# A change to a kernel

A Trainium2 kernel in raw Bass. Each change is traced through the code before it is run; then its result is given, and at the end why.

## The inputs

From the reference program:

~~~python
D_MODEL = 1024
BATCH = 1
SEQ = 512
DEPTH = 2
DEC_BATCH = 8
DEC_SEQ = 4
PAST_LEN = 4096
PAGE_SIZE = 128
N_A_LAYERS = DEPTH // 2
N_B_LAYERS = DEPTH - N_A_LAYERS
CONV_WIDTH = 31
D_FF = 4 * D_MODEL
N_HEADS = 8
QK_NOPE_DIM = 128
QK_ROPE_DIM = 64
V_HEAD_DIM = 128
Q_LORA = 768
KV_LORA = 256
ROPE_BASE = 10000.0
Q_BLOCK = 128
RMS_EPS = 1e-6
LN_EPS = 1e-5
ATTN_SCALE = (QK_NOPE_DIM + QK_ROPE_DIM) ** -0.5
kernel_name = 'yoco_conformer_conv_mla_decoder_step'
_drawn_inputs = setup_inputs
def setup_inputs(seed: int = 0) -> dict:
    key = jax.random.key(seed)
    ks = iter(jax.random.split(key, 40))
    f32 = jnp.float32
    n_pages = PAST_LEN // PAGE_SIZE
    n_used = DEC_BATCH * n_pages
    n_phys = (n_used * 5) // 4
    def nrm(shape, scale):
        return jax.random.normal(next(ks), shape, f32) * scale
    def gain(shape):
        return 1.0 + nrm(shape, 0.05)
    na, nbl = N_A_LAYERS, N_B_LAYERS
    d = D_MODEL
    page_table = jax.random.permutation(next(ks), n_phys)[:n_used].reshape(DEC_BATCH, n_pages).astype(jnp.int32)
    return {
        'x_prompt': nrm((BATCH, SEQ, d), 1.0),
        'x_sample': nrm((DEC_BATCH, DEC_SEQ, d), 1.0),
        'state_conv': nrm((na, DEC_BATCH, CONV_WIDTH - 1, d), 0.5),
        'cache_ckv': nrm((n_phys, PAGE_SIZE, KV_LORA), 1.0),
        'cache_kpe': nrm((n_phys, PAGE_SIZE, QK_ROPE_DIM), 1.0),
        'page_table': page_table,
        'g_mix': gain((DEPTH, d)),
        'g_ffn': gain((DEPTH, d)),
        'w_up': nrm((DEPTH, d, D_FF), d ** -0.5),
        'w_down': nrm((DEPTH, D_FF, d), 0.5 * D_FF ** -0.5),
        'w_pw1': nrm((na, d, 2 * d), d ** -0.5),
        'b_pw1': nrm((na, 2 * d), 0.02),
        'w_dw': nrm((na, CONV_WIDTH, d), CONV_WIDTH ** -0.5),
        'b_dw': nrm((na, d), 0.02),
        'g_cln': gain((na, d)),
        'b_cln': nrm((na, d), 0.02),
        'w_pw2': nrm((na, d, d), d ** -0.5),
        'b_pw2': nrm((na, d), 0.02),
        'g_kv_in': gain((d,)),
        'w_dkv': nrm((d, KV_LORA), d ** -0.5),
        'g_ckv': gain((KV_LORA,)),
        'w_kr': nrm((d, QK_ROPE_DIM), d ** -0.5),
        'w_uk': nrm((KV_LORA, N_HEADS, QK_NOPE_DIM), KV_LORA ** -0.5),
        'w_uv': nrm((KV_LORA, N_HEADS, V_HEAD_DIM), KV_LORA ** -0.5),
        'w_dq': nrm((nbl, d, Q_LORA), d ** -0.5),
        'g_q': gain((nbl, Q_LORA)),
        'w_uq': nrm((nbl, Q_LORA, N_HEADS * QK_NOPE_DIM), Q_LORA ** -0.5),
        'w_qr': nrm((nbl, Q_LORA, N_HEADS * QK_ROPE_DIM), Q_LORA ** -0.5),
        'w_o': nrm((nbl, N_HEADS * V_HEAD_DIM, d), (N_HEADS * V_HEAD_DIM) ** -0.5),
        'g_final': gain((d,)),
    }
def setup_inputs(seed=0):
    import zlib
    import numpy as np
    out = dict(_drawn_inputs(seed))
    spreads = {}
    factors = {'cache_ckv': 2.77,
     'cache_kpe': 5.254,
     'b_pw1': 2.716,
     'b_cln': 4.382,
     'b_pw2': 2.711,
     'g_q': 8.0}
    for name, (base, spread) in spreads.items():
        noise = np.random.default_rng([zlib.crc32(name.encode()), seed]).standard_normal(out[name].shape)
        drawn = base * np.exp(spread * noise) if base else spread * noise
        out[name] = __import__('jax').numpy.asarray(drawn.astype(out[name].dtype))
    for name, factor in factors.items():
        out[name] = (out[name] * factor).astype(out[name].dtype)
    return out
~~~

## The kernel

This version passes the check below. Parts that the changes do not touch are left out, as marked.

~~~python
from contextlib import ExitStack
import concourse.bass as bass
import numpy as np
from concourse import mybir
F32 = mybir.dt.float32
F32R = mybir.dt.float32r
I32 = mybir.dt.int32
ALU = mybir.AluOpType
ACT = mybir.ActivationFunctionType
AX = mybir.AxisListType
P = 128
D = 1024
DC = D // P
NP = 512
NB, NT = 8, 4
NS = NB * NT
T = NP + NS
HALF = T // 2
KH = DC // 2
# ... lines 20 to 26 left out
SB = 32
GROUPS = P // SB
# ... lines 29 to 36 left out
NH = 8
ROPE = 64
QL, KL = 768, 256
QC, KC = QL // P, KL // P
PAST, PAGE = 4096, 128
PAGES = PAST // PAGE
RPC = 8
# ... lines 44 to 51 stand in the diff
SPB = CPS // 2
# ... lines 53 to 58 stand in the diff
VEC, at = {}, 0
for name, n in (("g_mix0", DC), ("g_ffn0", DC), ("g_kv", DC), ("g_mix1", DC), ("g_ffn1", DC), ("g_final", DC),
                ("b_pw1", 2 * DC), ("b_dw", DC), ("g_cln", DC), ("b_cln", DC), ("b_pw2", DC), ("g_ckv", KC),
                ("g_q", QC), ("w_dw", DC * TAPS)):
    VEC[name] = at
    at += n
NVEC = at
CON, at = {}, 0
# ... lines 67 to 71 left out
    def __init__(self, eng, sem, lag=0, n=0):
        self.eng, self.sem, self.n = eng, sem, n - lag
# ... lines 74 to 80 left out
def plan():
# ... lines 82 to 113 left out
    def rotaries(n):
        units.append(Unit("qr", n, QC, block("qr", n, QC, P), 0))
        uq[0] = block("uq", 2 * n, QC, 2 * P)
# ... lines 117 to 135 left out
        x.after = None if held[x.place] is None else max(held[x.place:x.place + wide] + [units[u - 1].after or 0])
# ... lines 137 to 148 left out
def decoder_program(nc, xT, hist, vecs, diags, cons, rope_tab, rows0, page_table, cache_ckv, cache_kpe, w_pw1, w_pw2, w_up, w_down,
# ... lines 150 to 157 left out
    U_WO = at_u["wo", 0, 0]
# ... lines 159 to 165 left out
    with ExitStack() as ctx:
        def sb(name, shape, dt=F32, to=ctx):
            return to.enter_context(nc.sbuf_tensor(name, shape, dt))
        def sem(name):
            return ctx.enter_context(nc.semaphore(name))
        x = sb("x", [P, DC, T])
        shift_mem = ExitStack()
        shifted = sb("shifted", [P, SLOTS, GROUPS, SPAN], F32, shift_mem)
        shift_mem.close()
# ... lines 175 to 186 stand in the diff
        rows = sb("rows", [P, NB, CPS], I32)
        pt, r0 = sb("pt", [P, NB], I32), sb("r0", [P, CPS], I32)
        tap_mem = ExitStack()
        tap = sb("tap", [P, NB, NT, TAPS], F32, tap_mem)
        acc2 = sb("acc2", [P, T], F32, tap_mem)
        early_ones = sb("early_ones", [P, P], F32, tap_mem)
        tap_mem.close()
        wuv = sb("wuv", [P, KC, NH, P])
        ps = ctx.enter_context(nc.psum_tensor("ps", [P, 8, 512], F32))
# ... lines 196 to 233 left out
        smp_mem = ExitStack()
        nat0, kp0 = sb("nat0", [P, RPC * KL], F32, smp_mem), sb("kp0", [P, RPC * ROPE], F32, smp_mem)
        ss = sb("ss", [P, SK], F32, smp_mem)
        pts = sb("pts", [P, SETS, P], F32, smp_mem)
        pn = sb("pn", [NS, 2, P], F32, smp_mem)
        sn = sb("sn", [P, 2, NS], F32, smp_mem)
        fold_new = sb("fold_new", [P, SETS, NS], F32, smp_mem)
        fold_w = sb("fold_w", [P, 2, SPB, NS], F32, smp_mem)
        st, nmx = sb("st", [P, SETS, 2], F32, smp_mem), sb("nmx", [P, SETS], F32, smp_mem)
        stn, nmxn = sb("stn", [P, 2, 2], F32, smp_mem), sb("nmxn", [P, 2], F32, smp_mem)
        e_g = sb("e_g", [NS, SETS + 1, SPB, 2], F32, smp_mem)
        e_m, e_d = sb("e_m", [NS, 3], F32, smp_mem), sb("e_d", [NS, SETS + 1, SPB], F32, smp_mem)
        e_w, e_t = sb("e_w", [NS, SETS + 1, SPB], F32, smp_mem), sb("e_t", [NS, SETS + 1, SPB], F32, smp_mem)
# ... lines 247 to 257 stand in the diff
        last_mem = ExitStack()
        xh2, xl2 = sb("xh2", [P, DC, T], F32R, last_mem), sb("xl2", [P, DC, T], F32R, last_mem)
        yo = sb("yo", [P, DC, T], F32, last_mem)
        last_mem.close()
# ... lines 262 to 285 left out
        kcopy = sem("kcopy")
        vn_mm, k_hi, v_hi = sem("vn_mm"), sem("k_hi"), sem("v_hi")
        sc_mm, sc_max, pr_exp, pr_out = sem("sc_mm"), sem("sc_max"), sem("pr_exp"), sem("pr_out")
        pt_mm, pt_hi, pt_lo = sem("pt_mm"), sem("pt_hi"), sem("pt_lo")
# ... lines 290 to 296 stand in the diff
        n_mm, n_max, n_exp, n_pt, n_out = (sem(n) for n in ("n_mm", "n_max", "n_exp", "n_pt", "n_out"))
        zeros = sem("zeros")
        e_in, e_diff, e_exp, e_wn, e_fold, e_mm, e_out = (
            sem(n) for n in ("e_in", "e_diff", "e_exp", "e_wn", "e_fold", "e_mm", "e_out"))
# ... lines 301 to 304 left out
        ident = con[:, CON["ident"]:CON["ident"] + P]
# ... lines 306 to 308 left out
        ident32 = ident4[0:NS, :]
# ... lines 310 to 321 left out
            return sq[:, (SQUARES + i) % 2, PARTS[h]]
        def mask_prompt(i):
# ... lines 324 to 333 stand in the diff
        def bank_of(u):
            return 4 if u == 2 else 2 * (units[u].out % 2)
        def acc_of(u):
            return ps[:, bank_of(u):bank_of(u) + 2, 0:HALF]
        TA, TB = slice(0, HALF), slice(HALF, T)
# ... lines 339 to 342 left out
        wsum = wuv[:, :, :, :].rearrange("p c h m -> p (c h m)").rearrange("p (s k m) -> p s k m", s=4, k=KH)
        S1, S2, S3, S4 = range(4)
# ... lines 345 to 351 stand in the diff
        def pe_steps(c):
            return PE_TAPS // GROUPS if c < DC - 1 else STEPS
        def moved(c, s, g):
            n = NP + GROUPS * (pe_steps(c) - 1)
# ... lines 356 to 364 stand in the diff
        TGROUPS = [slice(0, 4 * P), slice(4 * P, 7 * P), slice(7 * P, 10 * P)]
        SBANK = [7, 6, 5, 4]
        RQ, RS, NSC_Q = rstd[:, 0:4], rstd[:, 4:4 + NS], rstd[:, 4 + NS:8 + NS]
        qns = acc[:, 0:NH * NS].rearrange("p (h s) -> p h s", s=NS)
        def weight(w, u):
            un = units[u]
            at = un.place * KH * P
# ... lines 372 to 395 left out
        def _(sp):
# ... lines 397 to 399 left out
            def load(n):
# ... lines 401 to 410 left out
                if name == "kr":
                    parts = [(j * ROPE, w_kr) for j in range(2)]
                elif name[:2] == "up":
                    parts = [(0, w_up[int(name[2])][:, i[0] * D + i[1] * P:i[0] * D + (i[1] + 2) * P])]
                elif name[:4] == "down":
                    parts = [(0, w_down[int(name[4])][i[0] * D:(i[0] + 1) * D, i[1] * P:(i[1] + 2) * P])]
                elif name == "dkv":
                    parts = [(0, w_dkv)]
                else:
                    w = dict(pw2=w_pw2, dq=w_dq, uq=w_uq, qr=w_qr, wo=w_o)[name]
                    parts = [(0, w[:, i * P:i * P + b["cols"]])]
# ... lines 422 to 434 left out
            def first_block(j):
                at = slice(units[j].col * DC, (units[j].col + P) * DC)
# ... lines 437 to 481 left out
        def _(pool):
            pf = nc.gpsimd
            def low(u):
                pool.wait_ge(w_hi, u + 1)
                pf.tensor_tensor(weight(wl, u), weight_raw(u), f32(weight(wh, u)), ALU.subtract).then_inc(w_lo, 1)
            def third_sum(layer, q):
# ... lines 488 to 492 left out
                pf.tensor_tensor(wsum[:, S3, :, :], a11, a21, ALU.subtract).then_inc(w_sum_pool, 1)
            def fourth_sum(layer, q):
                pool.wait_ge(w_sum_dve, 2 * (layer * PAIRS + q) + 2)
                a11, a12, a21, a22 = pair_raw(layer, q)
                pf.tensor_tensor(wsum[:, S4, :, :], a12, wsum[:, S2, :, :], ALU.subtract).then_inc(w_sum_pool, 1)
# ... lines 498 to 514 left out
            low(2)
            low(3)
# ... lines 517 to 524 stand in the diff
            pool.wait_ge(pool_at, CPS)
            for b in range(NB):
                pf.tensor_tensor(rows[:, b, :], rows[:, b, :], r0[:, :], ALU.add).then_inc(pool_at, 1)
# ... lines 528 to 531 left out
            for c in range(DC):
                pool.wait_ge(hi, DC + c + 1)
                pf.tensor_tensor(ml[:, c, :], v[:, c, :], f32(mh[:, c, :]), ALU.subtract).then_inc(lo, 1)
# ... lines 535 to 539 left out
            def gather(j):
                if j >= CB:
                    pool.wait_ge(ko_mm, 1 + (j - CB) // 2 + 1)
                at = rows[:, j // CPS, j % CPS:j % CPS + 1]
                pf.indirect_dma_start(latents(j), None, ck, bass.IndirectOffsetOnAxis(ap=at, axis=0)
                                      ).then_inc(c_in[j % CB], 16)
                pf.indirect_dma_start(rotaries(j), None, kk, bass.IndirectOffsetOnAxis(ap=at, axis=0)
                                      ).then_inc(c_in[j % CB], 16)
            for u in range(LD[0] + DC, U_WO):
                low(u)
                if u == UK[NH - 1]:
                    pool.wait_ge(pool_at, CPS + NB)
# ... lines 552 to 571 stand in the diff
        @block.scalar
        def _(act):
            af = nc.scalar
# ... lines 575 to 577 left out
            def load_roots():
                af.activation(eps[:, 2:3], eps[:, 0:1], ACT.Sqrt).then_inc(act_at, 1)
                own()
            def high(u):
# ... lines 582 to 595 left out
                af.activation(weight(wh, u), weight_raw(u), ACT.Copy).then_inc(w_hi, 1)
# ... lines 597 to 599 left out
            def split_hi(dst, a, scale=1.0):
                af.activation(dst, a, ACT.Copy, scale=scale).then_inc(hi, 1)
            nsq = [0]
            def square(a):
                lo_sq()
                af.activation(sq[:, nsq[0] % 2, :], a, ACT.Square).then_inc(sq_out, 1)
                nsq[0] += 1
            def root_of(dim, e=0, to=None):
                root_in()
                af.activation(halves(to or rstd[:, :]), SUMS, ACT.Sqrt, bias=eps[:, e:e + 1],
                              scale=1.0 / dim).then_inc(root, 1)
# ... lines 611 to 749 left out
            for part in (slice(0, 64), slice(64, P)):
                at = slice(0, 2) if part.start == 0 else slice(2, 4)
                split_hi(kr[part, at, :], kv[part, KC, 0:NP].unsqueeze(1).to_broadcast([64, 2, NP]))
            af.activation(k_new[:, :, :], kv[:, :, NP:T], ACT.Copy).then_inc(kcopy, 1)
# ... lines 754 to 759 left out
            def rotary_split(n):
                src_()
# ... lines 762 to 776 stand in the diff
                act.wait_ge(mm, PROJ[h] + 1)
                split_hi(halves(xh[:, QC + 1, :]), acc_of(PROJ[h]))
            def keys_high(h):
                ahead(UK[h])
                act.wait_ge(mm, UK[h] + 1)
                af.activation(knh[:, :], ps[:, 2 * (UK[h] % 2), :], ACT.Copy).then_inc(k_hi, 1)
            def values_high(n, a):
# ... lines 784 to 786 left out
                af.activation(vv[:, n % 2, 0, 2 * a:2 * a + 2, :].rearrange("p a b -> p (a b)"),
                              ps[:, 2 * (u % 2), :], ACT.Copy).then_inc(v_hi, 1)
            max_, pt_, pv_ = Seq(act, sc_max), Seq(act, pt_mm), Seq(act, pv_mm)
            def queries_s():
                act.wait_ge(qa_mm, 1)
# ... lines 792 to 803 stand in the diff
                    p = pr[:, POFF[i]:POFF[i] + P * (i + 1)]
                    af.activation(p, p, ACT.Exp, bias=stat[:, 0, i:i + 1], scale=-1.0,
                                  accum_out=stat[:, 1, i:i + 1]).then_inc(pr_exp, 1)
# ... lines 807 to 810 left out
            af.activation(v_new[:, :], ps[0:NS, 5, 0:KL], ACT.Copy).then_inc(kcopy, 1)
            root_in()
            af.activation(rstd[:, 0:4 + NS], ps[:, 6, 0:4 + NS], ACT.Sqrt, bias=eps[:, 0:1], scale=1.0 / QL).then_inc(root, 1)
# ... lines 814 to 818 left out
            for h in range(NH):
# ... lines 820 to 828 left out
                for g in range(3):
                    pt_()
                    af.activation(pth[:, TGROUPS[g]], ps[:, 4 + g, 0:TGROUPS[g].stop - TGROUPS[g].start], ACT.Copy).then_inc(pt_hi, 1)
                if h + 1 < NH:
                    if (h + 1) % 2 == 0:
                        rotary_split((h + 1) // 2)
                    keys_high(h + 1)
# ... lines 836 to 842 stand in the diff
                    rotary_samples((h + 1) // 2)
            def weights_out(b):
                act.wait_ge(e_diff, b + 1)
                af.activation(e_w[:, :, :], e_d[:, :, :], ACT.Exp, scale=SCALE).then_inc(e_exp, 1)
            def folded_out(b):
                act.wait_ge(e_mm, b + 1)
                af.activation(os_[:, :, :, NT * b:NT * b + NT].rearrange("p c h t -> p (c h) t"),
# ... lines 850 to 874 stand in the diff
            for c in range(DC):
                new_x(U_WO + c, xh2, "g_ffn1")
            mlp(1, "g_ffn1")
            for c in range(DC - 2):
# ... lines 879 to 882 left out
                af.activation(yo[:, c, :], x[:, c, :], ACT.Copy, scale=V("g_final", c)).then_inc(y_in, 1)
            def last_squared(i, h):
                act.wait_ge(last_in, 2 * h + i + 1)
                af.activation(last_square(i, h), x[:, DC - 2 + i, PARTS[h]], ACT.Square).then_inc(last_sq, 1)
            def last_scaled(i, h):
                c = DC - 2 + i
                af.activation(yo[:, c, PARTS[h]], x[:, c, PARTS[h]], ACT.Copy, scale=V("g_final", c)).then_inc(y_in, 1)
            def last_root(h):
                act.wait_ge(f_mm, 2 * h + 1)
                af.activation(t0[:, PART_ROOTS[h]], PART_SUMS[h], ACT.Sqrt, bias=eps[:, 0:1], scale=1.0 / D).then_inc(f_root, 1)
# ... lines 893 to 903 left out
        def _(dve):
# ... lines 905 to 907 left out
            def link(ins):
                ins.then_inc(dve_at, 1)
                own()
# ... lines 911 to 1092 left out
            def relu(dst, a, scale, sem_=None):
                ins = df.scalar_tensor_tensor(dst, a, 0.0, scale, ALU.max, ALU.mult)
# ... lines 1095 to 1204 left out
            for c in range(KC):
                df.scalar_tensor_tensor(kv[:, c, :], kv[:, c, :], V("g_ckv", c), rk[:, :], ALU.mult, ALU.mult).then_inc(src, 1)
# ... lines 1207 to 1220 left out
            def first_rotary():
                nrot[0] += 4
                dve.wait_ge(mm, QR[0] + 1)
                df.tensor_copy(halves(t0[:, :]), acc_of(QR[0])).then_inc(cos_out, 1)
# ... lines 1225 to 1227 left out
                df.tensor_tensor(t1[:, :], t1[:, :], sin, ALU.mult).then_inc(dve_at, 1)
                df.tensor_tensor(t0[:, :], t0[:, :], cos, ALU.mult).then_inc(dve_at, 1)
                own(2)
                df.tensor_tensor(t0[:, :], t0[:, :], t1[:, :], ALU.add).then_inc(src, 1)
                dve.wait_ge(src, FB * DC + 4)
            def query_scales():
                root_()
# ... lines 1235 to 1241 stand in the diff
                df.tensor_tensor(halves(t0[:, :]), acc_of(u), halves(cos), ALU.mult).then_inc(cos_out, 1)
                dve.wait_ge(rot, nrot[0])
                df.tensor_tensor(t1[:, :], t1[:, :], sin, ALU.mult).then_inc(freed, 1)
                dve.wait_ge(freed, units[u].done)
                dve.wait_ge(cos_out, n + 1)
                df.tensor_tensor(t0[:, :], t0[:, :], t1[:, :], ALU.add).then_inc(src, 1)
                dve.wait_ge(src, FB * DC + 4 + n)
            def rotary_split(n):
                hi_(2)
                nlo[0] += 2
                df.tensor_tensor(xh[64:P, QC, 0:NP], t0[0:64, 0:NP], f32(xh[0:64, QC, 0:NP]), ALU.subtract).then_inc(lo, 1)
                df.tensor_tensor(xl[0:64, QC, 0:NP], t0[64:P, 0:NP], f32(xl[64:P, QC, 0:NP]), ALU.subtract).then_inc(lo, 1)
            def rotary_samples(n):
                df.tensor_tensor(t0[:, NP:T], t0[:, NP:T], RS, ALU.mult).then_inc(rq_out, 1)
            def project(h):
# ... lines 1257 to 1259 left out
                df.tensor_tensor(qns[:, h, :], ps[:, 2 * (u % 2) + 1, HALF - NS:HALF], RS, ALU.mult).then_inc(freed, 1)
# ... lines 1261 to 1264 left out
            def values_low(n, a):
                vhi_()
# ... lines 1267 to 1278 stand in the diff
                for i in (3, 2, 1, 0):
                    sc_()
                    df.tensor_tensor_reduce(out=prob(i), in0=ps[:, SBANK[i], 0:P * (i + 1)], in1=mask_prompt(i), scale=NSC_Q[:, i:i + 1], scalar=BIG,
                                            op0=ALU.add, op1=ALU.min, accum_out=stat[:, 0, i:i + 1]).then_inc(sc_max, 1)
            def normed():
                exp_(4)
                link(df.reciprocal(stat[:, 2, :], stat[:, 1, :]))
                for i in (3, 2, 1, 0):
                    df.tensor_scalar(prob(i), prob(i), stat[:, 2, i:i + 1], None, ALU.mult).then_inc(pr_out, 1)
# ... lines 1288 to 1293 left out
            values_low(0, 1)
            rotary_samples(0)
# ... lines 1296 to 1301 stand in the diff
                    project(h + 1)
                for g in range(3):
# ... lines 1304 to 1306 left out
                if h + 1 < NH:
                    if (h + 1) % 2 == 0:
                        rotary_split((h + 1) // 2)
# ... lines 1310 to 1342 stand in the diff
                link(df.reciprocal(e_m[:, 2:3], e_m[:, 1:2]))
# ... lines 1344 to 1377 stand in the diff
                new_x(U_WO + c, xl2, xh2, "g_ffn1")
            mlp(1, FB * DC + 3 + NH // 2)
# ... lines 1380 to 1392 left out
            def outputs(h, cs):
                for c in cs:
                    df.tensor_tensor(yo[:, c, PARTS[h]], yo[:, c, PARTS[h]], PART_RSTD[h], ALU.mult).then_inc(y_out, 1)
# ... lines 1396 to 1409 left out
        def _(pe):
            tf = nc.tensor
# ... lines 1412 to 1522 left out
            for j in range(5):
                at = slice(0, P) if j < 4 else slice(P - NS, P)
# ... lines 1525 to 1606 left out
            def scores(h):
# ... lines 1608 to 1610 left out
                for i in (3, 2, 1, 0):
# ... lines 1612 to 1620 left out
                    tf.matmul(out, qr, kr[:, 2 - e, 0:n], start=False, stop=True).then_inc(sc_mm, 1)
            def turned(h):
                pe.wait_ge(pr_out, 4 * h + 4)
                for j in range(4):
                    for i in range(j, 4):
                        at = (3 * P if j == 3 else 0) + (i - j) * P
                        at = at - P if j == 3 else at
# ... lines 1628 to 1631 left out
            def outputs(h):
                pe.wait_ge(freed, units[UV[h // 2][1]].done)
                for j in range(4):
                    if j < 3:
                        pe.wait_ge(pt_lo, 3 * h + j + 1)
                    at = slice(TOFF[j], TOFF[j] + TW[j])
                    out = ps[:, 7, j * P:NP]
                    vh, vl = (vv[:, (h // 2) % 2, k, j, (h % 2) * P:(h % 2 + 1) * P] for k in range(2))
                    tf.matmul(out, vh, pth[:, at], start=(j == 0), stop=False)
                    tf.matmul(out, vh, ptl[:, at], start=False, stop=False)
                    m = tf.matmul(out, vl, pth[:, at], start=False, stop=(j == 3))
                m.then_inc(pv_mm, 1)
            def queries_s():
                pe.wait_ge(freed, units[PROJ[NH - 1]].done)
                for c in range(KC):
# ... lines 1647 to 1668 stand in the diff
            lo_(3)
            product(QR[0], xh, xl)
            for c in range(KC):
                m = tf.transpose(ps[0:NS, 5, c * P:(c + 1) * P], kv[:, c, NP:T], ident)
# ... lines 1673 to 1677 left out
            pe.wait_ge(kcopy, 2)
            for h in range(NH):
# ... lines 1680 to 1684 left out
                if h + 1 == NH:
                    queries_s()
                turned(h)
                if h + 1 < NH:
                    keys_product(h + 1)
# ... lines 1690 to 1707 stand in the diff
                        m = tf.matmul(ps[:, 4, n * NS:(n + 1) * NS], qs[:, c, SETS * n:SETS * (n + 1), :].rearrange("p a q -> p (a q)"),
                                      k_new[:, c, :], start=(c == 0), stop=(c == 2))
                m.then_inc(n_mm, 1)
# ... lines 1711 to 1722 stand in the diff
                pe.wait_ge(ko_out, 1 + SPB * (b + 1))
                out = FOLDED
                for c in range(KC):
                    cols = slice(c * P, (c + 1) * P)
                    for k in range(SPB):
                        tf.matmul(out[:, c * NS:(c + 1) * NS], oc[:, (SPB * b + k) % SETS, cols], fold_w[:, b % 2, k, :],
                                  start=(k == 0), stop=False)
                    m = tf.matmul(out[:, c * NS:(c + 1) * NS], onew[:, b // SETS, cols], fold_new[:, b % SETS, :], start=False, stop=True)
                m.then_inc(e_mm, 1)
            def probs_turned(i):
                pe.wait_ge(ks_exp, i + 1)
# ... lines 1734 to 1740 stand in the diff
                pe.wait_ge(ko_out, i + 1)
# ... lines 1742 to 1748 stand in the diff
                begin(u)
                hw, lw = weight(wh, u), weight(wl, u)
                for k in ks:
                    for n, (w, a) in enumerate(((hw, mh), (hw, ml), (lw, mh))):
                        tf.matmul(ps[:, 2 * (u % 2), 0:HALF], w[:, k, :], a[:, k, 0:HALF],
                                  start=(k == 0 and n == 0), stop=(k == DC - 1 and n == 2))
            def out_second(u):
                hw, lw = weight(wh, u), weight(wl, u)
                for k in range(DC):
                    for n, (w, a) in enumerate(((hw, mh), (hw, ml), (lw, mh))):
# ... lines 1759 to 1789 stand in the diff
                for k in range(KC):
                    m = tf.matmul(ps[:, 5, h * NS:(h + 1) * NS], wuv[:, k, h, :], os_[:, k, h, :], start=(k == 0), stop=(k == KC - 1))
            m.then_inc(s_mm, 1)
            out_first(U_WO + 1, range(DC))
# ... lines 1794 to 1814 left out
            def broadcast(h):
                pe.wait_ge(f_recip, h + 1)
                for i, j in enumerate(PART_BLOCKS[h]):
                    at = slice(0, P) if j < 4 else slice(P - NS, P)
# ... lines 1819 to 1836 left out
def kernel(x_prompt, x_sample, state_conv, cache_ckv, cache_kpe, page_table, g_mix, g_ffn, w_up, w_down,
# ... lines 1838 to 1856 left out
    cons = np.concatenate([np.eye(P), np.ones((P, P)),
                           np.zeros((P, NP - P)), tri, new, np.tile(np.eye(SB), (P // SB, 1))], 1).astype(np.float32)
# ... lines 1859 to 1889 left out
~~~

## The check

Each version is built for the chip and then run in the instruction-level simulator with its race detector on. The run must end, and the outputs must be finite and agree with the reference within bounds. A version can fail by a data race, a semaphore race, a deadlock, NaN or inf, wrong values, a read of memory that it has not written, or a refusal by the build. The simulator fills memory that was never written with NaN and refuses most reads of bytes that still belong to an earlier tile. The race detector takes semaphore waits and drains, with what follows from them, as order. Queue order serves between TensorE's matmuls and transposes, except in the row-tile case below; on another engine it does not order a compute instruction's write after an earlier compute instruction's read, whatever the distance. It also counts as data races, when nothing orders them, two engines on one PSUM bank and 32-partition quadrant, reads included; two matmuls from different row tiles of one tiling mode into one bank and quadrant; and two Pool instructions in which different Q7 cores both read or both write the same 16 partitions, the cores being counted from each operand's start partition. A wait on an engine's compute instruction covers its earlier compute instructions. Most reads of SBUF or PSUM bytes last written under another tensor's name are refused, padding included.

## Change 1, to the kernel above

~~~diff
--- before.py
+++ after.py
@@ -44,8 +44,9 @@
 CK = P * RPC
 CPS = PAST // CK
 NCH = NB * CPS
-CB = 7
-ORDER = (0, 2, 1, 3, 4, 5, 7, 6, 8, 9)
+CB = 6
+KT = 3
+QB = (KL + ROPE) // 32
 SETS = 4
 SK = CK // 2
 NSC = NCH // 2
@@ -53,6 +54,7 @@
 SMP_GAP = (DC * T - RPC * KL - RPC * ROPE - SK - SETS * P - 2 * P - 2 * NS - SETS * NS - 2 * SPB * NS
            - 2 * SETS - SETS - 4 - 2 - 2 * (SETS + 1) * SPB - 3 - 4 * (SETS + 1) * SPB)
 SCALE = float((P + ROPE) ** -0.5)
+KT_GAP = (2 * DC * T + NH * KL) - (DC * T + 2 * RPC * (KL + ROPE) + SETS * KL)
 BIG, MASKED = 3.0e38, 1.0e35
 RMS_EPS, LN_EPS = 1e-6, 1e-5
 ROPE_BASE = 10000.0
@@ -175,12 +177,15 @@
         mh, ml = sb("mh", [P, DC, T], F32R), sb("ml", [P, DC, T], F32R)
         raw = sb("raw", [P, 2, DC * 2 * P])
         wh, wl = sb("wh", [P, 2, D], F32R), sb("wl", [P, 2, D], F32R)
+        turned_mem = ExitStack()
+        qrep = sb("qrep", [P, QB, NB, NS], F32, turned_mem)
+        turned_mem.close()
         t0, t1 = sb("t0", [P, T]), sb("t1", [P, T])
         sq = sb("sq", [P, 2, T])
         acc = sb("acc", [P, T])
         rstd = sb("rstd", [P, T])
         vec, con = sb("vec", [P, NVEC]), sb("con", [P, NCON])
-        qs = sb("qs", [P, KC + 2, NB, NS])
+        qs = sb("qs", [P, KC + 1, NB, NS])
         eps = sb("eps", [P, 3])
         v_new = sb("v_new", [NS, KL])
         k_new = sb("k_new", [P, 3, NS])
@@ -247,11 +252,12 @@
         wn = sb("wn", [NS, SETS + 1, SPB], F32, smp_mem)
         sb("gap", [P, SMP_GAP], F32, smp_mem)
         nat1, kp1 = sb("nat1", [P, RPC * KL], F32, smp_mem), sb("kp1", [P, RPC * ROPE], F32, smp_mem)
+        nat2, kp2 = sb("nat2", [P, RPC * KL], F32, smp_mem), sb("kp2", [P, RPC * ROPE], F32, smp_mem)
+        oc = sb("oc", [P, SETS, KL], F32, smp_mem)
+        sb("gap2", [P, KT_GAP], F32, smp_mem)
+        kt = sb("kt", [P, KT, RPC * (KL + ROPE)], F32, smp_mem)
         nat = sb("nat", [P, CB - 3, RPC * KL], F32, smp_mem)
         kp = sb("kp", [P, CB - 3, RPC * ROPE], F32, smp_mem)
-        kt = sb("kt", [P, 10, SK], F32, smp_mem)
-        nat6, kp6 = sb("nat6", [P, RPC * KL], F32, smp_mem), sb("kp6", [P, RPC * ROPE], F32, smp_mem)
-        oc = sb("oc", [P, SETS, KL], F32, smp_mem)
         onew = sb("onew", [P, 2, KL], F32, smp_mem)
         os_ = sb("os_", [P, KC, NH, NS], F32, smp_mem)
         smp_mem.close()
@@ -290,7 +296,7 @@
         pv_mm, pv_hi, pv_lo = sem("pv_mm"), sem("pv_hi"), sem("pv_lo")
         qa_mm = sem("qa_mm")
         c_in = [sem(f"c_in{i}") for i in range(CB)]
-        kt_mm, kt_act, kt_dve = sem("kt_mm"), sem("kt_act"), sem("kt_dve")
+        kt_out, q_mm, q_out = sem("kt_out"), sem("q_mm"), sem("q_out")
         ks_mm, ks_max, ks_exp = sem("ks_mm"), sem("ks_max"), sem("ks_exp")
         kp_mm, kp_out = sem("kp_mm"), sem("kp_out")
         ko_mm, ko_out = sem("ko_mm"), sem("ko_out")
@@ -324,10 +330,10 @@
             return con[:, CON["mask"] + 384 - P * i:CON["mask"] + 512]
         def latents(j):
             m = j % CB
-            return nat[:, m - 2, :] if 2 <= m < CB - 1 else (nat0, nat1, nat6)[min(m, 2)][:, :]
+            return nat[:, m - 3, :] if m >= 3 else (nat0, nat1, nat2)[m][:, :]
         def rotaries(j):
             m = j % CB
-            return kp[:, m - 2, :] if 2 <= m < CB - 1 else (kp0, kp1, kp6)[min(m, 2)][:, :]
+            return kp[:, m - 3, :] if m >= 3 else (kp0, kp1, kp2)[m][:, :]
         mask_new = con[:, CON["maskn"]:CON["maskn"] + 2 * NS].rearrange("p (a b) -> p a b", a=2)
         def halves(ap):
             return ap.rearrange("p (a b) -> p a b", a=2)
@@ -345,7 +351,7 @@
         T1, T2, T3, T4N = range(4)
         def f32(ap):
             return ap.bitcast(F32)
-        RING = (0, 1, 2, 7)
+        QBANK = (0, 1, 2, 3, 0)
         SUMS = ps[:, 6:8, 0:HALF]
         def conv_bank(c):
             return 4 + c % 2 if c < DC - 1 else 0
@@ -356,9 +362,17 @@
             return shifted[SB * s:SB * (s + 1), c % SLOTS, g, 0:n], ext[SB * g:SB * (g + 1), c, s:s + n]
         blocks5 = [slice(j * P, (j + 1) * P) for j in range(4)] + [slice(T - P, T)]
         RSTD = ps[:, 4:6, :].rearrange("p a b -> p (a b)")[:, 0:T]
-        def keys_at(n):
-            return ps[:, RING[n % 4], :]
-        FOLDED = ps[:, 3, 0:KC * NS]
+        def keys_turned(n):
+            slot = kt[:, n % KT, :]
+            return slot[:, 0:RPC * KL], slot[:, RPC * KL:RPC * (KL + ROPE)]
+        def keys_block(n, par, l):
+            nope, roped = keys_turned(n)
+            if l < KL // 32:
+                return nope.rearrange("p (q two l k) -> p q two l k", two=2, l=KL // 32)[:, :, par, l, :]
+            return roped.rearrange("p (q two l k) -> p q two l k", two=2, l=ROPE // 32)[:, :, par, l - KL // 32, :]
+        SCORES = ps[:, 4:8, 0:P]
+        FOLDED = ps[:, 0, 0:KC * NS]
+        PROBS, VALUES = ps[:, 1, :], ps[:, 3, :]
         POFF = [0, P, 3 * P, 6 * P]
         TOFF = [0, 4 * P, 7 * P, 9 * P]
         TW = [4 * P, 3 * P, 2 * P, P]
@@ -517,8 +531,6 @@
             pool.wait_ge(w_lo, 4)
             pf.memset(qs[64:128, KC, :, :], 0.0).then_inc(zeros, 1)
             pool.wait_ge(zeros, 1)
-            pf.memset(qs[0:64, KC + 1, :, :], 0.0).then_inc(zeros, 1)
-            pool.wait_ge(zeros, 2)
             pool.wait_ge(s_idx, 32)
             for k in range(CPS):
                 pf.tensor_scalar(rows[:, :, k], pt[:, :], float(PAGE // RPC), None, ALU.mult).then_inc(pool_at, 1)
@@ -552,20 +564,34 @@
                     pool.wait_ge(mm, PROJ[NH - 1] + 1)
                     gather(0)
                     gather(1)
+            def folds(b):
+                pool.wait_ge(e_wn, b + 1)
+                if b > 1:
+                    pool.wait_ge(e_mm, b - 1)
+                for s in range(SETS):
+                    pf.tensor_tensor(fold_w[NS * s:NS * (s + 1), b % 2, :, :], ident32.unsqueeze(1).to_broadcast([NS, SPB, NS]),
+                                     wn[:, s, :].unsqueeze(2).to_broadcast([NS, SPB, NS]), ALU.mult).then_inc(e_fold, 1)
+                g = b % SETS
+                pf.tensor_scalar(fold_new[NS * g:NS * (g + 1), g, :], ident32, wn[:, SETS, 0:1], None, ALU.mult).then_inc(e_fold, 1)
             pool.wait_ge(qa_mm, 1)
             gather(2)
-            gather(3)
             pf.memset(fold_new[:, :, :], 0.0).then_inc(zeros, 1)
+            pool.wait_ge(zeros, 2)
+            pf.memset(e_g[:, SETS, :, 0], -BIG).then_inc(zeros, 1)
             pool.wait_ge(zeros, 3)
-            pf.memset(e_g[:, SETS, :, 0], -BIG).then_inc(zeros, 1)
+            pf.memset(e_g[:, SETS, :, 1], 0.0).then_inc(zeros, 1)
             pool.wait_ge(zeros, 4)
-            pf.memset(e_g[:, SETS, :, 1], 0.0).then_inc(zeros, 1)
-            pool.wait_ge(zeros, 5)
+            pool.wait_ge(pv_mm, NH)
+            for j in range(3, CB):
+                gather(j)
             low(U_WO)
             low(U_WO + 1)
-            pool.wait_ge(pv_mm, NH)
-            for j in range(4, NCH):
-                gather(j)
+            for i in range(NSC):
+                for j in (CB + 2 * i, CB + 2 * i + 1):
+                    if j < NCH:
+                        gather(j)
+                if i % SPB == SPB - 1:
+                    folds(i // SPB)
             for u in range(U_WO + 2, ML[1]):
                 low(u)
             mlp(1)
@@ -762,15 +788,10 @@
                 split_hi(xh[0:64, QC, 0:NP], t0[0:64, 0:NP])
                 split_hi(xl[64:P, QC, 0:NP], t0[64:P, 0:NP])
             def rotary_samples(n):
-                if n == 0:
-                    act.wait_ge(zeros, 2)
                 act.wait_ge(rq_out, n + 1)
                 for e in range(2):
-                    for half in range(2):
-                        af.activation(
-                            qs[64 * half:64 * half + 64, KC + half, :, NT * (2 * n + e):NT * (2 * n + e + 1)],
-                            t0[64 * e:64 * e + 64, NP:T].rearrange("p (b t) -> p b t", t=NT),
-                            ACT.Copy).then_inc(kcopy, 1)
+                    af.activation(qs[0:64, KC, :, NT * (2 * n + e):NT * (2 * n + e + 1)],
+                                  t0[64 * e:64 * e + 64, NP:T].rearrange("p (b t) -> p b t", t=NT), ACT.Copy).then_inc(kcopy, 1)
             def project(h):
                 if h > 0:
                     ahead(PROJ[h])
@@ -792,12 +813,9 @@
                 for c in range(KC):
                     af.activation(qs[:, c, :, :].rearrange("p b (h t) -> p h b t", t=NT),
                                   ps[:, 3, c * NH * NS:(c + 1) * NH * NS].rearrange("p (h b t) -> p h b t", h=NH, t=NT), ACT.Copy).then_inc(kcopy, 1)
-            def keys(i, groups):
-                if i >= NSC:
-                    return
-                for g in groups:
-                    act.wait_ge(kt_mm, 10 * i + g + 1)
-                    af.activation(kt[:, ORDER[g], :], keys_at(10 * i + g), ACT.Copy).then_inc(kt_act, 1)
+            def queries_out(m):
+                act.wait_ge(q_mm, m + 1)
+                af.activation(qrep[:, 2 * m:2 * m + 2, :, :].rearrange("p l b q -> p (l b q)"), ps[:, QBANK[m], :], ACT.Copy).then_inc(q_out, 1)
             def softmax():
                 for i in (3, 2, 1, 0):
                     max_()
@@ -836,7 +854,8 @@
                     if h // 2 + 1 < NH // 2:
                         values_high(h // 2 + 1, h % 2)
                 else:
-                    keys(0, (0, 2))
+                    for m in range(QB // 2):
+                        queries_out(m)
                 pv_()
                 af.activation(mh[:, h, 0:NP], ps[:, 7, :], ACT.Copy).then_inc(pv_hi, 1)
                 if h + 1 < NH and (h + 1) % 2 == 0:
@@ -850,25 +869,46 @@
                               FOLDED.rearrange("p (a t) -> p a t", t=NT), ACT.Copy).then_inc(e_out, 1)
             def probs_out(i):
                 act.wait_ge(kp_mm, i + 1)
-                af.activation(pts[:, :, :].rearrange("p a b -> p (a b)"), ps[:, 5, :], ACT.Copy).then_inc(kp_out, 1)
+                af.activation(pts[:, :, :].rearrange("p a b -> p (a b)"), PROBS, ACT.Copy).then_inc(kp_out, 1)
+            def values_out(i):
+                act.wait_ge(ko_mm, i + 2)
+                if i >= SETS:
+                    act.wait_ge(e_mm, (i - SETS) // SPB + 1)
+                af.activation(oc[:, i % SETS, :], VALUES[:, 0:KL], ACT.Copy).then_inc(ko_out, 1)
+            def collect(b):
+                act.wait_ge(ks_exp, SPB * (b + 1))
+                act.wait_ge(n_exp, 2)
+                act.wait_ge(zeros, 4)
+                if b > 0:
+                    act.wait_ge(e_wn, b)
+                at, g = SPB * (b % 2), NS * (b % SETS)
+                for s in range(SETS):
+                    af.activation(e_g[:, s, :, :], st[NS * s:NS * (s + 1), at:at + SPB, :], ACT.Copy).then_inc(e_in, 1)
+                af.activation(e_g[:, SETS, 0, :], stn[g:g + NS, b // SETS, :], ACT.Copy).then_inc(e_in, 1)
             act.wait_ge(n_max, 2)
             for n in range(2):
                 af.activation(sn[:, n, :], sn[:, n, :], ACT.Exp, bias=nmxn[:, n:n + 1], scale=SCALE,
                               accum_out=stn[:, n, 1:2]).then_inc(n_exp, 1)
-            keys(0, (4, 6))
             act.wait_ge(n_pt, 1)
-            af.activation(pn[:, :, :].rearrange("p a b -> p (a b)"), ps[0:NS, 5, 0:2 * P], ACT.Copy).then_inc(n_out, 1)
-            keys(0, (8,))
+            af.activation(pn[:, :, :].rearrange("p a b -> p (a b)"), PROBS[0:NS, 0:2 * P], ACT.Copy).then_inc(n_out, 1)
             for i in range(NSC):
+                if i > 0:
+                    values_out(i - 1)
+                if i > 0 and i % SPB == 0:
+                    weights_out(i // SPB - 1)
                 act.wait_ge(ks_max, i + 1)
-                af.activation(ss[:, :], ps[:, 3 + i % 2, :], ACT.Exp, bias=nmx[:, i % SETS:i % SETS + 1], scale=SCALE,
-                              accum_out=st[:, i % SETS, 1:2]).then_inc(ks_exp, 1)
+                af.activation(ss[:, :].rearrange("p (q g k) -> p g q k", q=SETS, g=GROUPS), SCORES.rearrange("p g (q k) -> p g q k", q=SETS), ACT.Exp,
+                              bias=nmx[:, i % SETS:i % SETS + 1], scale=SCALE, accum_out=st[:, i % SETS, 1:2]).then_inc(ks_exp, 1)
+                if i == 0:
+                    act.wait_ge(ko_mm, 1)
+                    af.activation(onew[:, :, :].rearrange("p a b -> p (a b)"), VALUES, ACT.Copy).then_inc(ko_out, 1)
+                probs_out(i)
+                if i % SPB == SPB - 1:
+                    collect(i // SPB)
                 if i > SPB and i % SPB == 1:
                     folded_out(i // SPB - 1)
-                keys(i + 1, (0, 2, 4, 6, 8))
-                probs_out(i)
-                if i % SPB == SPB - 1:
-                    weights_out(i // SPB)
+            weights_out(NB - 1)
+            values_out(NSC - 1)
             folded_out(NB - 1)
             act.wait_ge(s_mm, 1)
             af.activation(mh[:, :, NP:T], ps[:, 5, 0:NH * NS].rearrange("p (h s) -> p h s", s=NS), ACT.Copy).then_inc(s_hi, 1)
@@ -1235,7 +1275,7 @@
                 link(df.reciprocal(rstd[:, 0:4 + NS], rstd[:, 0:4 + NS]))
                 link(df.tensor_scalar(NSC_Q, RQ, -SCALE, None, ALU.mult))
             def rotary_turn(n):
-                dve.wait_ge(kcopy, 2 + 4 * n)
+                dve.wait_ge(kcopy, 2 + 2 * n)
                 u = QR[n]
                 nrot[0] += 4
                 dve.wait_ge(mm, u + 1)
@@ -1267,12 +1307,15 @@
                 high, low_ = (vv[:, n % 2, k, 2 * a:2 * a + 2, :].rearrange("p a b -> p (a b)") for k in range(2))
                 df.tensor_tensor(low_, ps[:, 2 * (UV[n][a] % 2), :], f32(high), ALU.subtract).then_inc(freed, 1)
             sc_, exp_, pth_, pvh_ = Seq(dve, sc_mm), Seq(dve, pr_exp), Seq(dve, pt_hi), Seq(dve, pv_hi)
-            def keys(i, groups):
-                if i >= NSC:
+            def turn_keys(n, parts=(0, 1)):
+                if n >= NCH:
                     return
-                for g in groups:
-                    dve.wait_ge(kt_mm, 10 * i + g + 1)
-                    df.tensor_copy(kt[:, ORDER[g], :], keys_at(10 * i + g)).then_inc(kt_dve, 1)
+                for k in parts:
+                    if k == 0:
+                        dve.wait_ge(c_in[n % CB], 32 * (n // CB + 1))
+                        if n >= KT:
+                            dve.wait_ge(ks_mm, (n - KT) // 2 + 1)
+                    df.transpose(keys_turned(n)[k], (latents(n), rotaries(n))[k]).then_inc(kt_out, 1)
             def prob(i):
                 return pr[:, POFF[i]:POFF[i] + P * (i + 1)]
             def softmax():
@@ -1296,6 +1339,8 @@
             for h in range(NH):
                 softmax()
                 normed()
+                if h + 1 == NH:
+                    turn_keys(0, (0,))
                 if h + 1 < NH:
                     if (h + 1) % 2 == 0:
                         rotary_turn((h + 1) // 2)
@@ -1310,33 +1355,15 @@
                     keys_low(h + 1)
                     if h // 2 + 1 < NH // 2:
                         values_low(h // 2 + 1, h % 2)
-                else:
-                    keys(0, (1,))
                 pvh_()
                 df.tensor_tensor(ml[:, h, 0:NP], ps[:, 7, :], f32(mh[:, h, 0:NP]), ALU.subtract).then_inc(pv_lo, 1)
                 if h + 1 < NH and (h + 1) % 2 == 0:
                     rotary_samples((h + 1) // 2)
-            def collect(b):
-                dve.wait_ge(ks_exp, SPB * (b + 1))
-                dve.wait_ge(n_exp, 2)
-                dve.wait_ge(zeros, 5)
-                at, g = SPB * (b % 2), NS * (b % SETS)
-                for s in range(SETS):
-                    df.tensor_copy(e_g[:, s, :, :], st[NS * s:NS * (s + 1), at:at + SPB, :]).then_inc(e_in, 1)
-                df.tensor_copy(e_g[:, SETS, 0, :], stn[g:g + NS, b // SETS, :]).then_inc(e_in, 1)
-            def folds(b):
-                dve.wait_ge(e_wn, b + 1)
-                if b > 1:
-                    dve.wait_ge(e_mm, b - 1)
-                for s in range(SETS):
-                    df.tensor_tensor(fold_w[NS * s:NS * (s + 1), b % 2, :, :], ident32.unsqueeze(1).to_broadcast([NS, SPB, NS]),
-                                     wn[:, s, :].unsqueeze(2).to_broadcast([NS, SPB, NS]), ALU.mult).then_inc(e_fold, 1)
-                g = b % SETS
-                df.tensor_scalar(fold_new[NS * g:NS * (g + 1), g, :], ident32, wn[:, SETS, 0:1], None, ALU.mult).then_inc(e_fold, 1)
-            def weights(b):
+            def weights_first(b):
                 dve.wait_ge(e_in, (SETS + 1) * (b + 1))
                 link(df.tensor_reduce(e_m[:, 0:1], e_g[:, :, :, 0], AX.XY, ALU.max))
                 df.tensor_scalar(e_d[:, :, :], e_g[:, :, :, 0], e_m[:, 0:1], None, ALU.subtract).then_inc(e_diff, 1)
+            def weights_second(b):
                 dve.wait_ge(e_exp, b + 1)
                 link(df.tensor_tensor(e_t[:, :, :], e_w[:, :, :], e_g[:, :, :, 1], ALU.mult))
                 link(df.tensor_reduce(e_m[:, 1:2], e_t[:, :, :], AX.XY, ALU.add))
@@ -1344,34 +1371,25 @@
                 if b > 0:
                     dve.wait_ge(e_fold, (SETS + 1) * b)
                 df.tensor_scalar(wn[:, :, :], e_w[:, :, :], e_m[:, 2:3], None, ALU.mult).then_inc(e_wn, 1)
-            def values_out(i):
-                dve.wait_ge(ko_mm, i + 2)
-                if i >= SETS:
-                    dve.wait_ge(e_mm, (i - SETS) // SPB + 1)
-                df.tensor_copy(oc[:, i % SETS, :], ps[:, 6, 0:KL]).then_inc(ko_out, 1)
             dve.wait_ge(n_mm, 1)
             link(df.tensor_tensor(sn[:, :, :], ps[:, 4, 0:2 * NS].rearrange("p (a b) -> p a b", a=2), mask_new, ALU.min))
             link(df.tensor_reduce(stn[:, :, 0], sn[:, :, :], AX.X, ALU.max))
             df.tensor_scalar(nmxn[:, :], stn[:, :, 0], -SCALE, None, ALU.mult).then_inc(n_max, 2)
-            keys(0, (3, 5, 7, 9))
+            turn_keys(0, (1,))
+            turn_keys(1)
             for i in range(NSC):
+                turn_keys(2 * i + 2)
+                if i > 0 and i % SPB == 0:
+                    weights_first(i // SPB - 1)
                 dve.wait_ge(ks_mm, i + 1)
                 m = st[:, i % SETS, 0:1]
-                link(df.tensor_reduce(m, ps[:, 3 + i % 2, :], AX.X, ALU.max))
+                link(df.tensor_reduce(m, SCORES, AX.XY, ALU.max))
                 df.tensor_scalar(nmx[:, i % SETS:i % SETS + 1], m, -SCALE, None, ALU.mult).then_inc(ks_max, 1)
-                if i == 0:
-                    dve.wait_ge(ko_mm, 1)
-                    df.tensor_copy(onew[:, :, :].rearrange("p a b -> p (a b)"), ps[:, 6, :]).then_inc(ko_out, 1)
-                keys(i + 1, (1, 3, 5, 7, 9))
-                if i > 0:
-                    values_out(i - 1)
-                if i % SPB == SPB - 1:
-                    collect(i // SPB)
-                    weights(i // SPB)
-                elif i > 0:
-                    folds(i // SPB - 1)
-            folds(NB - 1)
-            values_out(NSC - 1)
+                if i > 0 and i % SPB == 0:
+                    weights_second(i // SPB - 1)
+                turn_keys(2 * i + 3)
+            weights_first(NB - 1)
+            weights_second(NB - 1)
             dve.wait_ge(s_hi, 1)
             df.tensor_tensor(ml[:, :, NP:T], ps[:, 5, 0:NH * NS].rearrange("p (h s) -> p h s", s=NS), f32(mh[:, :, NP:T]), ALU.subtract).then_inc(s_lo, 1)
             for c in range(DC):
@@ -1647,22 +1665,15 @@
                     for h in range(NH):
                         m = tf.matmul(ps[:, 3, (c * NH + h) * NS:(c * NH + h + 1) * NS], wukT[:, h, c * P:(c + 1) * P], qns[:, h, :], start=True, stop=True)
                 m.then_inc(qa_mm, 1)
-            def keys(i, groups):
-                if i >= NSC:
-                    return
-                for o in groups:
-                    g = ORDER[o]
-                    j, k = 2 * i + g // 5, g % 5
-                    if k == 0:
-                        pe.wait_ge(c_in[j % CB], 32 * (j // CB + 1))
-                    n = 10 * i + o
-                    if n >= 4:
-                        pe.wait_ge((kt_act, kt_dve)[n % 2], (n - 4) // 2 + 1)
-                    for q in range(4):
-                        a = (rotaries(j)[:, 2 * q * ROPE:2 * (q + 1) * ROPE] if k == 4 else
-                             latents(j)[:, (2 * q + k // 2) * KL + (k % 2) * P:(2 * q + k // 2) * KL + (k % 2 + 1) * P])
-                        m = tf.transpose(keys_at(n)[:, q * P:(q + 1) * P], a, ident)
-                    m.then_inc(kt_mm, 1)
+            def queries_turned(m):
+                if m == QB // 2 - 1:
+                    pe.wait_ge(q_out, 1)
+                for e in range(2):
+                    l = 2 * m + e
+                    o = tf.matmul(ps[:, QBANK[m], e * NB * NS:(e + 1) * NB * NS],
+                                  ident[:, 32 * (l % 4):32 * (l % 4) + 32].unsqueeze(1).to_broadcast([P, GROUPS, 32]),
+                                  qs[:, l // 4, :, :].rearrange("p b q -> p (b q)"), start=True, stop=True)
+                o.then_inc(q_mm, 1)
             lo_(7)
             keys_product(0)
             values_product(0, 0)
@@ -1690,18 +1701,25 @@
                     if h // 2 + 1 < NH // 2:
                         values_product(h // 2 + 1, h % 2)
                 else:
-                    keys(0, range(3))
+                    pe.wait_ge(kcopy, 2 + 2 * NH // 2 + KC)
+                    for m in range(QB // 2):
+                        queries_turned(m)
                 outputs(h)
-            def scores_s(i, c):
+            def scores_s(i):
                 b = i // SPB
-                pe.wait_ge(kt_act, 5 * i + (4, 5, 5)[c])
-                pe.wait_ge(kt_dve, 5 * i + (3, 4, 5)[c])
-                for s in range(SETS):
-                    q = qs[:, c if c < KC else KC + s % 2, b, :]
-                    k = kt[:, 5 * (s // 2) + (2 * (s % 2) + c if c < KC else 4), :]
-                    m = tf.matmul(ps[NS * s:NS * (s + 1), 3 + i % 2, :], q, k, start=(c == 0), stop=(c == 2))
-                if c == 2:
-                    m.then_inc(ks_mm, 1)
+                pe.wait_ge(kt_out, 4 * i + 4)
+                if i == 0:
+                    pe.wait_ge(q_out, QB // 2)
+                    pe.wait_ge(n_max, 2)
+                else:
+                    pe.wait_ge(ks_exp, i)
+                for l in range(QB):
+                    for s in range(SETS):
+                        for g in range(GROUPS):
+                            rows_ = slice(32 * g, 32 * g + 32)
+                            m = tf.matmul(ps[NS * s:NS * (s + 1), 4 + g, 0:P], qrep[rows_, l, b, :], keys_block(2 * i + s // 2, s % 2, l)[rows_],
+                                          start=(l == 0), stop=(l == QB - 1))
+                m.then_inc(ks_mm, 1)
             def scores_new():
                 for n in range(2):
                     for c in range(3):
@@ -1711,12 +1729,12 @@
             def probs_new():
                 pe.wait_ge(n_exp, 2)
                 for n in range(2):
-                    m = tf.transpose(ps[0:NS, 5, n * P:(n + 1) * P], sn[:, n, :], ident)
+                    m = tf.transpose(PROBS[0:NS, n * P:(n + 1) * P], sn[:, n, :], ident)
                 m.then_inc(n_pt, 1)
             def values_new():
                 pe.wait_ge(n_out, 1)
                 for n in range(2):
-                    m = tf.matmul(ps[:, 6, n * KL:(n + 1) * KL], pn[:, n, :], v_new[:, :], start=True, stop=True)
+                    m = tf.matmul(VALUES[:, n * KL:(n + 1) * KL], pn[:, n, :], v_new[:, :], start=True, stop=True)
                 m.then_inc(ko_mm, 1)
             def folded(b):
                 pe.wait_ge(e_fold, (SETS + 1) * (b + 1))
@@ -1734,7 +1752,7 @@
                 if i == 0:
                     pe.wait_ge(n_out, 1)
                 for q in range(SETS):
-                    m = tf.transpose(ps[:, 5, q * P:(q + 1) * P], ss[:, q * P:(q + 1) * P], ident)
+                    m = tf.transpose(PROBS[:, q * P:(q + 1) * P], ss[:, q * P:(q + 1) * P], ident)
                 m.then_inc(kp_mm, 1)
             def values(i):
                 pe.wait_ge(kp_out, i + 1)
@@ -1742,7 +1760,7 @@
                 for q in range(SETS):
                     for s in range(SETS):
                         r = 2 * q + s % 2
-                        m = tf.matmul(ps[NS * s:NS * (s + 1), 6, 0:KL], pts[:, q, NS * s:NS * (s + 1)],
+                        m = tf.matmul(VALUES[NS * s:NS * (s + 1), 0:KL], pts[:, q, NS * s:NS * (s + 1)],
                                       latents(2 * i + s // 2)[:, r * KL:(r + 1) * KL], start=(q == 0), stop=(q == SETS - 1))
                 m.then_inc(ko_mm, 1)
             def out_first(u, ks):
@@ -1759,31 +1777,26 @@
                         m = tf.matmul(ps[:, 2 * (u % 2) + 1, 0:HALF], w[:, k, :], a[:, k, HALF:T],
                                       start=(k == 0 and n == 0), stop=(k == DC - 1 and n == 2))
                 m.then_inc(mm, 1)
-            pe.wait_ge(kcopy, 2 + 4 * NH // 2 + KC)
             scores_new()
             pe.wait_ge(pv_lo, NH)
-            keys(0, range(3, 8))
             probs_new()
-            keys(0, range(8, 10))
             for i in range(NSC):
-                if i > SPB and i % SPB == 0:
-                    pe.wait_ge(e_out, i // SPB - 1)
-                for c in range(3):
-                    scores_s(i, c)
-                if i > 0:
-                    values(i - 1)
-                else:
+                scores_s(i)
+                if i == 0:
                     values_new()
                 if i > SPB and i % SPB == 1:
+                    if i // SPB > 1:
+                        pe.wait_ge(e_out, i // SPB - 1)
                     folded(i // SPB - 1)
-                keys(i + 1, range(9))
+                if i == NSC - 1:
+                    out_first(U_WO, range(3))
                 probs_turned(i)
-                keys(i + 1, (9,))
-            out_first(U_WO, range(3))
-            values(NSC - 1)
-            out_first(U_WO, range(3, 6))
+                if i == NSC - 1:
+                    out_first(U_WO, range(3, 5))
+                values(i)
+            out_first(U_WO, range(5, DC))
+            pe.wait_ge(e_out, NB - 1)
             folded(NB - 1)
-            out_first(U_WO, range(6, DC))
             pe.wait_ge(e_out, NB)
             pe.wait_ge(kp_out, NSC)
             for h in range(NH):
~~~

### Trace

1. Hunks in order.
- Constants: `CB` 7→6, `KT = 3`, `QB = 10`, `KT_GAP`; `ORDER` removed.
- Memory: `qrep` overlays `t0`, `t1`, `sq` and part of `acc`. `qs` loses one plane. `nat2/kp2`, `oc`, `gap2`, `kt`, `nat`, `kp` are relaid.
- Semaphores: `kt_out`, `q_mm`, `q_out` replace the `kt_*` ones. Banks: scores 4-7, `FOLDED` 0, `PROBS` 1, `VALUES` 3, `QBANK` 0-3.
- Pool: one memset is gone, the gathers are reordered, and `folds` moves here.
- ACT: `queries_out`, `values_out` and `collect` arrive. `rotary_samples` halves and loses its zeros wait.
- DVE: `turn_keys`; weights split into two parts.
- PE: `queries_turned`, row-tiled `scores_s`, new loop order.

2. Space, in floats. `KT_GAP` = 4352+2048-5120-1024 = 256. After the first `DC*T` come 2560+2560+1024+256 = 6400, then `kt` 7680, `nat` 6144 and `kp` 1536, together 21760. The old sum was 2560+8192+2048+5120+2560+1024 = 21504. The growth is 256, and `qs` shrinks by 256. The end of this area does not move.

3. `qrep` is 10·256·4 = 10240 bytes. `t0`, `t1` and `sq` take 8704, so it also covers `acc` up to byte 1536, `qns` included; `rstd` starts at 10880 and is untouched. Is `qns` still being read? ACT writes only after `q_mm`, which PE reaches after `queries_s` and `kcopy` 12 (2 + 4·2 + 2). The last `t0` readers are ACT's `rotary_samples(3)`, counted in those 12, and DVE's split, whose `lo` feeds the scores. The visible users are closed.

4. Query arithmetic. Output row 32g+a receives `qs[32*(l%4)+a, l//4]`, the feature 32l+a. For l=8,9 this is plane 2, partitions 0-63, the rope part. Columns number 256 per l and two l fill one bank. m=4 reuses bank 0 after `q_out` 1. Values are right.

5. Key arithmetic. The Trainium skill's VectorE page says the transpose works on independent 32×32 blocks. Then kt[32g+a, 32c+k] = latent[32g+k, 32c+a], with c = 8r+l. `keys_block` picks r = 2q+par, giving [32,4,32]. ACT stores column q·128+32g+k, and `values` multiplies by r = 2q+s%2. They match.

6. Row tiles: row tile g writes only bank 4+g, column tile s only quadrant s, so each start at l=0 clears its own region. Earlier users of banks 4-7: `n_max` 2 closes bank 4, `pt_lo` closes 4-6, `pv_lo` 8 closes 7. Later trips wait `ks_exp, i`, which follows DVE's maximum through `ks_max`.

7. Zeros. `rotary_samples(0)` no longer waits for the memset of `qs[64:128, KC]`, yet PE reads those rows. ACT now writes only rows 0-63. Pool does `pool.wait_ge(zeros, 1)` before later `low` calls, and PE needs their low parts for the projections. The memset is ordered before `queries_turned`. Later zeros counts run 2, 3, 4, matching `collect`.

8. Overlays. `gather(2)` lands on the offsets after `nat1/kp1`, up to 9520, and waits `qa_mm`, which completes after scores(7) and the last visible `wukT` read. `turn_keys(0, (0,))` writes offsets 10800..12848 during h=7. `exp_(4)` implies all four score products ended. The allocation order is left out. Part 1 and chunk 1 follow `n_mm`, after outputs(7). Gathers 3-5 wait `pv_mm`.

9. First trips. PE `scores_s(0)` needs `kt_out` 4: chunks 0, 1. DVE turns 2, takes `ks_mm` 1, gives `ks_max` 1, turns 3 (waits `ks_mm` 1). `scores_s(1)` needs 8. Chunk 6 at i=2 needs `ks_mm` 2 and `c_in[0]` 64; gather(6) needs `ko_mm` 2, values(0). `ks_exp` 1 and `kp_out` 1 come in ACT's trip 0, `kp_out` 1 after `onew` has taken bank 3. No cycle.

10. Middle trips. ACT collects batch 0 at i=1; DVE gives `e_diff` 1 at i=2, ACT's `weights_out(0)` comes at i=2 after `values_out(1)`, and `e_wn` 1 follows. Pool trip 1 folds (`e_fold` 5), and PE `folded(0)` at i=3 needs `ko_out` 3, reached by `values_out(1)` in ACT i=2. `collect(1)` waits `e_wn` 1. `values_out(4)` needs `e_mm` 1. At Pool trip 5, folds(2) needs `e_wn` 3 (DVE i=6) and `e_mm` 1; gathers 16 and 17 already precede it. These run.

11. Last trips. i=15: folded(6) waits `e_out` 6, met at ACT i=13. folded(7) needs `e_fold` 40, `ko_out` 17 and `e_out` 7. ACT gives weights first, then `values_out(15)`, which needs `ko_mm` 17 and, of `e_mm`, only 6. No deadlock.

12. Does `out_first(U_WO)` meet `FOLDED` in bank 0? It writes bank `2 * (u % 2)`. An even `U_WO` would lose columns under folded(7). The plan's count is left out. Bank 2 alone is free of 0, 1 and 3, and an odd `U_WO` would use it; this stays unproved.

13. Slot reuse. `pts` and `ss` are rewritten after the `kp_mm` that follows their PE reads. `st` slot 0 is rewritten at i=4, after DVE took `e_in` 5 at i=2. `c_in` gets 32 per use, and gather(n+6) follows PE's use of chunk n, itself after DVE's wait.

14. Pool folds: operands are all in SBUF. With s=1, cores 0 and 1 write partitions 32-63, while `low` writes them with cores 2 and 3. The GPSIMD page of the Trainium skill says consecutive Pool instructions are no barrier between cores. The fold_new memset is closed by `zeros` 2. Before folds(0) stand `low(U_WO)` and `low(U_WO + 1)`, with no Pool wait on `w_lo`, though the older memset on partition 64 has `pool.wait_ge(w_lo, 4)`. An indirect chain can be drawn: gather(6) is issued by Pool after both, DVE waits `c_in[0]` 64 before `weights_first(0)`, and folds(0) waits `e_wn` 1. It holds if that wait covers Pool's earlier instructions; a DMA completion makes this less sure. After folds(7), `low(U_WO + 2)` needs `w_hi`, whose ACT instruction follows `folded_out(7)`, hence `e_fold` 40.

15. Weighing: values, counts and waits agree wherever printed. The riskiest new access is folds(0) writing partitions 32-127 from cores 0 and 1 after the two `low` calls, closed, if at all, only through `dve.wait_ge(c_in[n % CB], 32 * (n // CB + 1))`. Should that fail, a data race comes first. The bank of `U_WO` and the overlay order are smaller doubts. The forecast leans to a pass.

Verdict before the run: it passes the check (chance of passing: 62 in 100).

### Result

The version was refused by the build.

~~~text
AssertionError: matmul: the stationary operand (lhsT) lowers to [[864, 128], [0, 4], [1, 32]], which must be a [K, M] pattern with exactly one free dimension (got 3 dims including the partition dim); slice or rearrange lhsT so its free dims merge (the compiler back end: "RHS AP can only have one free dimension")
  line 1893, in kernel: decoder_program(nc, *aps)
  line 1427, in decoder_program: @block.tensor
  line 1706, in _: queries_turned(m)
  line 1673, in queries_turned: o = tf.matmul(ps[:, QBANK[m], e * NB * NS:(e + 1) * NB * NS],
~~~

## Why change 1 failed

Another version passed the same check. Against the failing version (the hunks that bear on the fault; 5 others are left out):

~~~diff
--- before.py
+++ after.py
@@ -368,8 +369,8 @@
         def keys_block(n, par, l):
             nope, roped = keys_turned(n)
             if l < KL // 32:
-                return nope.rearrange("p (q two l k) -> p q two l k", two=2, l=KL // 32)[:, :, par, l, :]
-            return roped.rearrange("p (q two l k) -> p q two l k", two=2, l=ROPE // 32)[:, :, par, l - KL // 32, :]
+                return nope.rearrange("p (q two l k) -> p q two l k", two=2, l=KL // 32, k=32)[:, :, par, l, :]
+            return roped.rearrange("p (q two l k) -> p q two l k", two=2, l=ROPE // 32, k=32)[:, :, par, l - KL // 32, :]
         SCORES = ps[:, 4:8, 0:P]
         FOLDED = ps[:, 0, 0:KC * NS]
         PROBS, VALUES = ps[:, 1, :], ps[:, 3, :]
@@ -564,15 +565,6 @@
                     pool.wait_ge(mm, PROJ[NH - 1] + 1)
                     gather(0)
                     gather(1)
-            def folds(b):
-                pool.wait_ge(e_wn, b + 1)
-                if b > 1:
-                    pool.wait_ge(e_mm, b - 1)
-                for s in range(SETS):
-                    pf.tensor_tensor(fold_w[NS * s:NS * (s + 1), b % 2, :, :], ident32.unsqueeze(1).to_broadcast([NS, SPB, NS]),
-                                     wn[:, s, :].unsqueeze(2).to_broadcast([NS, SPB, NS]), ALU.mult).then_inc(e_fold, 1)
-                g = b % SETS
-                pf.tensor_scalar(fold_new[NS * g:NS * (g + 1), g, :], ident32, wn[:, SETS, 0:1], None, ALU.mult).then_inc(e_fold, 1)
             pool.wait_ge(qa_mm, 1)
             gather(2)
             pf.memset(fold_new[:, :, :], 0.0).then_inc(zeros, 1)
@@ -885,6 +875,15 @@
                 for s in range(SETS):
                     af.activation(e_g[:, s, :, :], st[NS * s:NS * (s + 1), at:at + SPB, :], ACT.Copy).then_inc(e_in, 1)
                 af.activation(e_g[:, SETS, 0, :], stn[g:g + NS, b // SETS, :], ACT.Copy).then_inc(e_in, 1)
+            def folds(b):
+                act.wait_ge(e_wn, b + 1)
+                if b > 1:
+                    act.wait_ge(e_mm, b - 1)
+                for s in range(SETS):
+                    for k in range(SPB):
+                        af.activation(fold_w[NS * s:NS * (s + 1), b % 2, k, :], ident32, ACT.Copy, scale=wn[:, s, k:k + 1]).then_inc(e_fold, 1)
+                g = b % SETS
+                af.activation(fold_new[NS * g:NS * (g + 1), g, :], ident32, ACT.Copy, scale=wn[:, SETS, 0:1]).then_inc(e_fold, 1)
             act.wait_ge(n_max, 2)
             for n in range(2):
                 af.activation(sn[:, n, :], sn[:, n, :], ACT.Exp, bias=nmxn[:, n:n + 1], scale=SCALE,
@@ -1670,9 +1672,9 @@
                     pe.wait_ge(q_out, 1)
                 for e in range(2):
                     l = 2 * m + e
-                    o = tf.matmul(ps[:, QBANK[m], e * NB * NS:(e + 1) * NB * NS],
-                                  ident[:, 32 * (l % 4):32 * (l % 4) + 32].unsqueeze(1).to_broadcast([P, GROUPS, 32]),
-                                  qs[:, l // 4, :, :].rearrange("p b q -> p (b q)"), start=True, stop=True)
+                    for g in range(GROUPS):
+                        o = tf.matmul(ps[32 * g:32 * g + 32, QBANK[m], e * NB * NS:(e + 1) * NB * NS], ident[:, 32 * (l % 4):32 * (l % 4) + 32],
+                                      qs[:, l // 4, :, :].rearrange("p b q -> p (b q)"), start=True, stop=True)
                 o.then_inc(q_mm, 1)
             lo_(7)
             keys_product(0)
~~~

The builder stops in `queries_turned`, the first time it builds the changed matmul (m = 0, l = 0). Its stationary operand is `ident[:, 32 * (l % 4):32 * (l % 4) + 32].unsqueeze(1).to_broadcast([P, GROUPS, 32])`. The partition dimension steps 864, which is the row length of `con` (128 + 128 + 384 + 128 + 64 + 32). The broadcast then adds `[0, 4]`, and the slice adds `[1, 32]`.

To merge into one run of 128 columns, the outer step would have to be 32. It is 0, so two free dimensions remain. The deciding rule, that lhsT must be a [K, M] pattern with exactly one free dimension, comes from the message.

Hunk 8 removes the cause. It loops over `g` and passes the plain slice `ident[:, 32 * (l % 4):32 * (l % 4) + 32]`, a [128, 32] operand. The output goes to `ps[32 * g:32 * g + 32, ...]`. Four 32-row matmuls give the same four copies that the broadcast was meant to give, so this cures the fault and does not silence the check. Each is a complete product with `start=True, stop=True`, and nothing accumulates, so a later start in the same bank and quadrant loses no sum.

On a chip. The build refuses this version, so no program exists and nothing reaches a chip.

The trace in hindsight. Step 4 went wrong. It worked out which feature lands in row 32g+a and ended "Values are right", but never wrote down the access pattern of lhsT. `.unsqueeze(1).to_broadcast([P, GROUPS, 32])` puts a step of 0 outside a step of 1, a new form for a stationary operand. That should have raised the legality question.

Step 5 is also incomplete. It took `keys_block` as yielding [32, 4, 32]. The printed calls give `two` and `l` but neither `q` nor `k`, so 2048 = q·2·8·k has no single solution, and the rope call has the same gap. Hunk 2 adds `k=32`. A second refusal there is likely, not run.

Step 14 left a doubt about Pool's `folds` against the `low` calls. The passing version does not have it: hunk 3 removes the Pool function and hunk 5 puts it on ScalarE. The space numbers of steps 2 and 3 recount correctly. The doubt of step 12 about the bank of `U_WO` concerns lines that stay as they are in the passing version, which passed.

To carry over. When a change gives a matmul a broadcast or rearranged stationary operand, write out its [step, count] list and check that the free dimensions merge into one. In a new `rearrange`, check that at most one factor of each group is left unnamed.
